# A change to a kernel

A Trainium2 kernel in raw Bass. Each change is traced through the code before it is run; then its result is given, and at the end why.

## The inputs

From the reference program:

~~~python
D_MODEL = 1024
BATCH = 1
SEQ = 256
DEPTH = 2
N_MIXERS = 2
N_RET = (DEPTH + 1) // 2
N_LRU = DEPTH // 2
RET_HEADS = D_MODEL // 256
RET_DK = 256
RET_DV = 2 * RET_DK
RET_QK_W = RET_HEADS * RET_DK
RET_V_W = RET_HEADS * RET_DV
RET_CHUNK = 128
ROPE_BASE = 10000.0
LRU_WIDTH = 1536
LRU_BLOCK = 256
LRU_BLOCKS = LRU_WIDTH // LRU_BLOCK
LRU_CONV = 4
LRU_C = 8.0
D_FF = ((8 * D_MODEL // 3 + 255) // 256) * 256
NORM_EPS = 1e-6
DEPTH_2 = 1
GRID_W = 64
CTX_LEN = 256
D_SSD = D_MODEL
SSD_HEADDIM = 64
SSD_HEADS = D_SSD // SSD_HEADDIM
SSD_GROUPS = 4
SSD_HEADS_PER_GROUP = SSD_HEADS // SSD_GROUPS
SSD_STATE = 128
CONV_W = 5
CHUNK = 128
CONV_DIM = D_SSD + 2 * SSD_GROUPS * SSD_STATE
D_FOURIER = D_MODEL // 2
FOURIER_GROUPS = 4
FOURIER_CH = D_FOURIER // FOURIER_GROUPS
D_MIX = D_SSD + D_FOURIER
D_PROJ = D_SSD + CONV_DIM + 2 * SSD_HEADS + D_FOURIER
N_EXPERT_GROUPS = 4
EXPERTS_PER_GROUP = 8
N_EXPERTS = N_EXPERT_GROUPS * EXPERTS_PER_GROUP
TOP_K_INNER = 2
def setup_inputs(seed=0):
    out = dict(first_inputs(seed))
    for name, value in second_inputs(seed + 1).items():
        if name != "x":
            out[name + "_2"] = value
    return out
def setup_inputs(seed=0):
    import zlib
    import numpy as np
    out = dict(_drawn_inputs(seed))
    spreads = {}
    factors = {'lru_gate_b': 14.461,
     'ctx_2': 4.232,
     'norm1_2': 2.885,
     'conv_b_2': 8.0,
     'd_skip_2': 200.0,
     'ssd_norm_2': 3.546,
     'b_rg_2': 21.957,
     'b_re_2': 18.345,
     'norm2_2': 3.251}
    for name, (base, spread) in spreads.items():
        noise = np.random.default_rng([zlib.crc32(name.encode()), seed]).standard_normal(out[name].shape)
        drawn = base * np.exp(spread * noise) if base else spread * noise
        out[name] = jnp.asarray(drawn.astype(out[name].dtype))
    for name, factor in factors.items():
        out[name] = (out[name] * factor).astype(out[name].dtype)
    return out
~~~

## The kernel

This version passes the check below. Parts that the changes do not touch are left out, as marked.

~~~python
from contextlib import ExitStack
import numpy as np
import concourse.bass as bass
from concourse import mybir
F32 = mybir.dt.float32
F32R = mybir.dt.float32r
I32 = mybir.dt.int32
ALU = mybir.AluOpType
ACT = mybir.ActivationFunctionType
AX_X = mybir.AxisListType.X
P = 128
T = 256
D = 1024
KD = D // P
# ... lines 15 to 18 left out
KL = LW // P
# ... lines 20 to 29 left out
NG, NJ, FE = 4, 8, 512
NE = NG * NJ
KE = FE // P
CAP = 64
# ... lines 34 to 36 left out
CHUNK = BPC * P
# ... lines 38 to 40 left out
STAT, MODB = 6, 7
# ... lines 42 to 132 left out
    for pair in range(SH // 2):
# ... lines 134 to 152 left out
def two_blocks(nc, a, out):
    ctx = ExitStack()
    with ctx:
# ... lines 156 to 161 left out
        def sem(name):
            return ctx.enter_context(nc.semaphore(name))
        ps = ctx.enter_context(nc.psum_tensor("ps", [P, 8, 512], F32))
        base = {}
        ring = [sb(f"ring{s}", [P, UNIT]) for s in range(RING)]
        X = sb("X", [P, KD, T])
        ones = sb("ones", [P, P])
# ... lines 169 to 174 left out
        mod = sb("mod", [P, 6 * KD, 2])
# ... lines 176 to 178 left out
        small = sb("small", [P, 640])
# ... lines 180 to 182 left out
        HM = sb("HM", [P, 2 * KD, T])
        SQ = sb("SQ", [P, KD, T])
        work = sb("work", [P, 13888])
        H, M = HM[:, 0:KD, :], HM[:, KD:2 * KD, :]
# ... lines 187 to 189 left out
        lnb, rstd = lr2[:, 0, :], lr2[:, 1, :]
        def cut(v, *dims):
            if len(dims) == 1:
                return v
            if len(dims) == 2:
                return v.rearrange("p (a b) -> p a b", b=dims[1])
            return v.rearrange("p (a b c) -> p a b c", b=dims[1], c=dims[2])
        def at(off, *dims, of=None):
            return cut((work if of is None else of)[:, off:off + int(np.prod(dims))], *dims)
        def col(name, i=0, n=1, rows=P):
            return vec[0:rows, VOFF[name][0] + i:VOFF[name][0] + i + n]
# ... lines 201 to 229 left out
        sp8, nsp8 = small[:, 96:96 + KL], small[:, 108:108 + KL]
        lsp = at(120, 3, KL, of=small)
# ... lines 232 to 241 left out
        xs_tok, b_tok = at(5632, 4, D), at(9728, 2, KB * P)
# ... lines 243 to 248 left out
        elog, sneg, stot = small[0:ND, 161:162], small[0:ND, 160:161], small[0:ND, 162:163]
        tok6 = at(256, 6, ND, of=small)
        xw = cut(ring[SLOT[DENSE - 1]][:, :], 4, D)
# ... lines 252 to 262 left out
        y_hi, y_lo = over("work", 5632, "y_hi", KX, T), over("work", 7680, "y_lo", KX, T)
        rstd_tok, dev_tok = small[:, 452:454], small[:, 454:456]
        shift_bias = small[:, 456:456 + NG + NE]
        csil_flat = csil[:, :, :].rearrange("p a b -> p (a b)")
# ... lines 267 to 273 stand in the diff
        rt = at(704, 24, 64)
        S2, SGb, SGt = over("work", 2240, "S2", 2, 2, T), at(3264, 2, 2, T), over("work", 4288, "SGt", 2, T)
        xg = at(7504, 2, KD, T)
        gs, hs, hT = at(4800, FE), at(5312, FE), at(6848, KE, P)
        yp_hi, yp_lo = over("work", 5824, "yp_hi", D), over("HM", 0, "yp_lo", D)
        gcol = at(448, 2, 1, of=small)
        slot_full = [sem(f"slot_full{i}") for i in range(RING)]
        x_in = [sem(f"x_in{j}") for j in range(4)]
        first_in = [sem(f"first_in{j}") for j in range(4)]
# ... lines 283 to 285 left out
        s = {n: sem(n) for n in (
            "ld_vec", "rtok_full", "rtok_ready", "g_ready", "gate_hi", "gate_lo",  "ld_glob", "ld_ret", "ld_ssd", "ld_ctx", "ld_wdt", "ld_wfour", "ld_route", "four_hi_ready", "y_hi_ready", "y_lo_ready", "dev_ready", "rtk_ready", "bias_ready",
            "ones_set", "csil_zero", "csil_ready", "w_hi_ready", "w_lo_ready", "chunk_used", "in_hi_ready", "in_lo_ready",
            "sq_ready", "osq_ready", "sum_ready", "silu_ready", "hid_ready", "gy_ready", "pool_ready", "pool_step", "stats_full", "rstd_ready", "scaled_ready", "h_ready", "x_ready", "rope_done",
# ... lines 290 to 293 left out
            "eq_ready", "sel_ready", "gath_full", "xg_ready", "sc_full", "sc_free", "gu_full", "gs_ready",
            "hs_ready", "ht_full", "ht_ready", "y_full", "yp_ready", "ylo_ready", "thi_ready", "gcol_ready", "out_done", "dve_step", "act_step")}
        def bank(t):
            return ps[:, t % ROT, :]
# ... lines 298 to 314 left out
        def await_unit(eng, u):
            if u:
                eng.wait_ge(slot_full[SLOT[u]], 16 * (TURN[u] + (SLOT[u] != 0)))
            else:
                for j in range(4):
                    eng.wait_ge(first_in[j], 16)
        NORMS = [("ret", 0), ("x", 0), ("ffn", 0), ("x", 1), ("lru", 0), ("x", 2), ("ffn", 1), ("x", 3), ("v", 0), ("h", 0),
                 ("h", 1)]
        def await_norm(eng, n):
# ... lines 324 to 332 left out
            else:
                eng.wait_ge(s["h_ready"] if kind == "h" else s["x_ready"], KD * (i + 1))
        block = ctx.enter_context(nc.Block())
        @block.sync
        def _(sp):
            sp.dma_start(vec[:, :], a["vec"]).then_inc(s["ld_vec"], 16)
            for j, piece in enumerate(("x", "w", "x", "w", "x", "x", "w", "w")):
                if piece == "x":
                    n = (0, None, 1, None, 2, 3)[j]
                    sp.dma_start(X[:, 2 * n:2 * n + 2, :], a["x"][:, 2 * n:2 * n + 2, :]).then_inc(x_in[n], 16)
                else:
                    n = (None, 0, None, 1, None, None, 2, 3)[j]
                    part = slice(n * CHUNK, (n + 1) * CHUNK)
                    sp.dma_start(ring[0][:, part], a["dense"][0][:, part]).then_inc(first_in[n], 16)
            for u in range(1, DENSE):
                if TURN[u]:
                    sp.wait_ge(slot_used[SLOT[u]], TURN[u])
                if u == DENSE - 1:
                    await_full(sp, TILE["state", SG_ - 1])
                sp.dma_start(ring[SLOT[u]][:, :], a["dense"][u]).then_inc(slot_full[SLOT[u]], 16)
            def load_expert(n, unit):
                i = EXPERT_SLOT[n]
                sp.dma_start(ring[i][:, :], a["experts"][bass.ds(unit, 1)].rearrange("u p n -> (u p) n")).then_inc(
                    slot_full[i], 16)
            def expert_rest(done):
                with sp.Fori(0, EXPERT_UNITS // RING - 1) as b:
                    for n in range(RING):
                        early = 2 if n == RING - 1 else 1
                        sp.wait_ge(slot_used[EXPERT_SLOT[n]], b + done + (DENSE_USES[EXPERT_SLOT[n]] + early))
                        load_expert(n, b * RING + n + RING)
            for n in range(RING):
                if EXPERT_SLOT[n] == PART_SLOT:
                    sp.wait_ge(s["chunk_used"], CHUNKS)
                else:
                    if EXPERT_SLOT[n] == FOUR_SLOT:
                        sp.wait_ge(s["chunk_used"], MIX0 + FG)
                    sp.wait_ge(slot_used[EXPERT_SLOT[n]], DENSE_USES[EXPERT_SLOT[n]])
                load_expert(n, n)
            expert_rest(0)
            sp.wait_ge(s["route_ready"], 1)
            n_rounds = sp.value_load(rounds[0:1, 0:1], min_val=1, max_val=T // CAP)
            with sp.If(n_rounds > 1):
                with sp.Fori(1, n_rounds) as r:
                    for n in range(RING):
                        early = 1 if n == RING - 1 else 0
# ... lines 378 to 390 stand in the diff
            pool.dma_start(upper[:, :], a["glob"][:, CAP + P:CAP + 2 * P]).then_inc(s["ld_glob"], 16)
            pool.dma_start(wdt[:, :, :], a["wdt"]).then_inc(s["ld_wdt"], 16)
            steps = [0]
            def settle(x):
                x.then_inc(s["pool_step"], 1)
                steps[0] += 1
                pool.wait_ge(s["pool_step"], steps[0])
# ... lines 398 to 421 left out
            for j in range(4):
                c2 = cx[:, 2 * j:2 * j + 2, :]
                pool.tensor_tensor(out=c2, in0=c2, in1=lnb.unsqueeze(1).to_broadcast([P, 2, T]), op=ALU.mult).then_inc(s["ctx_v"], 1)
# ... lines 425 to 436 left out
            for h in range(SH):
# ... lines 438 to 441 left out
                pool.tensor_tensor(out=cut(ce_at[h % 4], 2, T), in0=cut(act2[:, h % 2, :], 2, T), in1=cg, op=ALU.mult).then_inc(
# ... lines 443 to 446 left out
            pool.tensor_tensor(out=SQ[:, 0, :], in0=SQ[:, 0, :], in1=SQ[:, 1, :], op=ALU.add).then_inc(s["sum_ready"], 1)
        @block.tensor
        def _(pe):
            left = []
            def weights(name, i):
                u = UNIT_AT[name, i]
                await_unit(pe, u)
# ... lines 454 to 456 left out
            def mm(o, l, r, start, stop, inc=None):
                i = pe.matmul(o, l, r, start=start, stop=stop)
                if left:
                    assert inc is None
                    i.then_inc(left.pop(), 1)
                elif inc is not None:
                    i.then_inc(inc, 1)
                return i
# ... lines 465 to 527 left out
            def mod_rows(i):
                w = weights("mod", i)
                if i == 0:
                    pe.wait_ge(s["csil_ready"], 1)
                t = TILE["mod", i]
                await_room(pe, t)
                strips = P // STRIP
                for c in range(KD):
                    rows = slice(c % strips * STRIP, (c % strips + 1) * STRIP)
                    mm(bank(t)[rows, :], csil[:, c, :], w[:, c * 512:(c + 1) * 512], c < strips, c >= KD - strips,
                       bank_full[t % ROT] if c == KD - 1 else None)
            def mod_cols(i):
                await_read(pe, TILE["mod", i])
                for m in range(4):
                    n = 2 * (4 * i + m)
                    mm(ps[:, MODB, n:n + 2], act2[:, i % 2, m * P:(m + 1) * P], col("fold", 0, 2), True, True,
                       s["mod_full"] if m == 3 else None)
            def norm_sums(squares):
                for j in range(4):
                    squares(j)
                    for c in (2 * j, 2 * j + 1):
                        mm(ps[:, STAT, 0:T], ones[:, :], SQ[:, c, :], c == 0, c == KD - 1,
                           s["stats_full"] if c == KD - 1 else None)
            def squares_of_input(i):
                return lambda j: pe.wait_ge(s["sq_ready"], 4 * i + j + 1)
            def squares_of_output(i):
                return lambda j: pe.wait_ge(s["osq_ready"], 4 * i + j + 1)
            def next_input(i, name, units):
                if i:
                    chunk_end()
                    norm_sums(squares_of_output(i - 1))
                for u in units:
                    mod_rows(u)
                def after(c):
                    if c == 4:
                        pe.wait_ge(s["sum_ready"], i + 1)
                        mm(ps[:, STAT, 0:T], ones[:, :], sq2[:, 0, :], True, True, s["stats_full"])
# ... lines 565 to 572 left out
            pe.wait_ge(s["ones_set"], 1)
# ... lines 574 to 576 left out
            for tau in range(2):
                mm(ps[:, STAT, T + tau:T + tau + 1], rstd[:, tau * P:(tau + 1) * P], ones[:, 0:1], True, True,
# ... lines 579 to 693 left out
            def both(m):
                t, n = TILE["ssd_xs", m], CHUNK_AT["ssd_xs"][0] + m
                await_room(pe, t)
                if m == KX // 2:
                    await_unit(pe, UNIT_AT["ssd_xs", 1])
# ... lines 699 to 725 left out
            await_unit(pe, UNIT_AT["ssd_xs", 0])
# ... lines 727 to 737 left out
            await_unit(pe, UNIT_AT["ssd_c", 0])
# ... lines 739 to 856 left out
            def logits(j):
                t = TILE["route", 0]
                await_read(pe, TILE["mix_out", j])
                for tau in range(2):
                    for c in (2 * j, 2 * j + 1):
                        last = tau == 1 and c == KD - 1
                        mm(bank(t)[:, tau * 64:tau * 64 + NG + NE], X[:, c, tau * P:(tau + 1) * P], wr[c // 4][:, c % 4, :],
# ... lines 864 to 868 left out
            for b in range(KD * (KX + FG)):
                c, m = ((KX + b // KD) % (KX + FG), b % KD) if b < n_outer else (2 + (b - n_outer) % 6, (b - n_outer) // 6)
                t = TILE["mix_out", m // 2]
                if b == 0:
                    await_unit(pe, UNIT_AT["mix_out", 0])
# ... lines 874 to 899 left out
            for tau in range(2):
                for n, c in enumerate((0, KD - 2, KD - 1)):
                    mm(ps[:, STAT, T + tau:T + tau + 1], SQ[:, c, tau * P:(tau + 1) * P], ones[:, 0:1], n == 0, n == 2,
                       s["rtok_full"] if tau == 1 and n == 2 else None)
            for half in range(2):
                for tau in range(2):
                    tt = TILE["t_tok", 2 * half + tau]
                    await_room(pe, tt)
                    turned(tt, [X[:, 4 * half + c, tau * P:(tau + 1) * P] for c in range(4)])
            t = TILE["route", 1]
            await_room(pe, t)
            pe.wait_ge(s["msk_ready"], 1)
            mm(bank(t)[:, 0:NE], upper[:, :], msk[:, 0, :], True, True)
            mm(bank(t)[:, NE:2 * NE], ones[:, :], msk[:, 0, :], True, False)
            mm(bank(t)[:, NE:2 * NE], upper[:, :], msk[:, 1, :], False, True, bank_full[t % ROT])
# ... lines 915 to 923 stand in the diff
                        mm(o, yp_hi[:, c * P:(c + 1) * P], SGt[:, par, :], True, False)
                        i = mm(o, yp_lo[:, c * P:(c + 1) * P], SGt[:, par, :], False, True)
                    i.then_inc(s["sc_full"], 1)
            def gather(tp, half, first):
                for c in range(4 * half, 4 * half + 4):
                    o = ps[:, first + c % 4 // 2, c % 2 * T:(c % 2 + 1) * T]
# ... lines 930 to 936 left out
            for half in range(2):
                for tau in range(2):
                    await_read(pe, TILE["t_tok", 2 * half + tau])
                if half == 0:
                    pe.wait_ge(s["eq_ready"], 1)
                gather(0, half, GATHER0[half])
            pe.wait_ge(s["route_ready"], 1)
            pe.wait_ge(s["moe_init"], 1)
            n_rounds = pe.value_load(rounds[0:1, 0:1], min_val=1, max_val=T // CAP)
            with pe.Fori(0, n_rounds) as r:
                with pe.Fori(0, EXPERT_UNITS // BODY) as b:
                    turns = r * (EXPERT_UNITS // BODY) + b
                    for n in range(4):
                        pair, tp, par = turns * 4 + n, n // 2, n % 2
                        def await_half(j):
                            i = EXPERT_SLOT[j]
                            pe.wait_ge(slot_full[i], turns * (16 * BODY // RING) + 16 * (DENSE_USES[i] - (i == 0) + n + 1))
                            return ring[i]
                        def release_half(j):
                            left.append(slot_used[EXPERT_SLOT[j]])
# ... lines 957 to 964 stand in the diff
                                    w = await_half(2 * up + c // 4)
                                    if c:
                                        release_half(2 * up)
                                if par == 0 and up == 0:
                                    pe.wait_ge(s["xg_ready"], turns * 16 + (8 * tp + c + 1))
                                for e in range(2):
                                    lo = par * P + e * CAP
                                    mm(ps[e * CAP:(e + 1) * CAP, up, :], xg[:, tp, c, lo:lo + CAP],
# ... lines 973 to 975 left out
                        pe.wait_ge(s["sc_free"], turns * 20 + (5 * n + 5))
                        for tau in range(2):
                            i = pe.transpose(ps[:, 6 + (5 * n + 4) % 2, tau * P:(tau + 1) * P],
                                             SGb[:, tp, tau, par * P:(par + 1) * P], ident[:, :])
                        i.then_inc(s["sc_full"], 1)
                        pe.wait_ge(s["sel_ready"], turns * 2 + (tp + 2))
                        gather(1 - tp, par, 2)
                        pe.wait_ge(s["hs_ready"], pair + 1)
                        for c in range(KE):
                            i = pe.transpose(ps[:, 0, c * P:(c + 1) * P], hs[:, c * P:(c + 1) * P], ident[:, :])
                        i.then_inc(s["ht_full"], 1)
                        pe.wait_ge(s["ht_ready"], pair + 1)
                        for c in range(KE):
# ... lines 989 to 992 left out
                            for half in range(2):
                                for e in range(2):
                                    lo = (2 * e + c % 2) * D + half * 512
# ... lines 996 to 1004 stand in the diff
            steps = [0]
            def fn(o, i, f, inc=None, **kw):
                x = act.activation(o, i, f, **kw)
                if inc is not None:
                    x.then_inc(inc, 1)
                return x
            def settle(x):
                x.then_inc(s["act_step"], 1)
                steps[0] += 1
                act.wait_ge(s["act_step"], steps[0])
            def read(t, o, f=ACT.Copy, cols=512, **kw):
                await_full(act, t)
                fn(o, bank(t)[:, 0:cols], f, bank_read[t % ROT], **kw)
            def pairs(v, j):
                return v[:, 2 * j:2 * j + 2, :].rearrange("p a b -> p (a b)")
            def squares(src, ready):
                for j in range(4):
                    ready(j)
                    fn(pairs(SQ, j), pairs(src, j), ACT.Square, s["sq_ready"])
            def inv_rms(n):
                act.wait_ge(s["stats_full"], n + 1)
                if n:
                    await_norm(act, n - 1)
                settle(fn(lnb[:, :], ps[:, STAT, 0:T], ACT.Ln, scale=1.0 / D, bias=col("eps")))
                fn(rstd[:, :], lnb[:, :], ACT.Exp, s["rstd_ready"], scale=-0.5)
            def next_input(i, name, units):
                first = CHUNK_AT[name][0]
                if i:
                    inv_rms(2 * i - 1)
                for j in range(4):
                    for c in (2 * j, 2 * j + 1):
                        if i:
                            act.wait_ge(s["x_ready"], KD * (i - 1) + c + 1)
                        else:
                            act.wait_ge(x_in[j], 16)
                        fn(in_hi[:, c, :], X[:, c, :], ACT.Identity, s["in_hi_ready"], scale=col("norm_g", 2 * i * KD + c))
                        if i == 0 and c == 2 * j and j < 3:
                            weights_hi(j + 1)
                    fn(pairs(sq2, j), pairs(X, j), ACT.Square, s["sq_ready"])
# ... lines 1044 to 1048 left out
                inv_rms(2 * i)
            def mod_read(i):
                if i >= 2:
                    act.wait_ge(s["mod_full"], i - 1)
                read(TILE["mod", i], act2[:, i % 2, :])
            def mixer_out(name, before=None):
                for j in range(4):
# ... lines 1056 to 1059 left out
                    fn(pairs(SQ, j), bank(t), ACT.Square, s["osq_ready"])
                    fn(pairs(M, j), bank(t), ACT.Copy, bank_read[t % ROT])
            def x_after(i):
                return lambda j: act.wait_ge(s["x_ready"], KD * i + 2 * j + 2)
            chunk = [0]
            def weights_hi(upto):
                for n in range(chunk[0], upto):
                    u, lo = CHUNK_UNIT[n]
                    if u:
                        await_unit(act, u)
                    else:
                        act.wait_ge(first_in[n], 16)
# ... lines 1072 to 1077 left out
                    fn(part_hi(n)[:, :], ring[SLOT[u]][:, lo:lo + CHUNK], ACT.Copy, s["w_hi_ready"])
                chunk[0] = max(chunk[0], upto)
            def input_hi(i):
                for c in range(KD):
# ... lines 1082 to 1087 stand in the diff
            fn(csil[:, :, 0:2], cut(col("c", 0, 2 * KD), KD, 2), ACT.Silu, s["csil_ready"])
            for j in range(8):
                weights_hi(chunks_by("ret_g", j))
                await_read(act, TILE["g", j])
                fn(pairs(sg, j), pairs(sg, j), ACT.Silu, s["g_ready"])
            for j in range(8):
                h, tau = divmod(j, 2)
                weights_hi(chunks_by("ret_v", h))
                if j == 0:
                    act.wait_ge(s["rtok_ready"], 1)
                    act.wait_ge(s["lsp_dve"], 1)
                    fn(lsp[:, 0, :], lsp[:, 0, :], ACT.Exp, s["lsp_act"], scale=-1.0)
                if j == 2:
                    act.wait_ge(s["lsp_dve"], 2)
                    fn(lsp[:, 2, :], lsp[:, 1, :], ACT.Ln, s["lsp_act"])
                read(TILE["v", j], v[:, tau, h * DV:(h + 1) * DV], ACT.Identity, scale=rtok[:, tau:tau + 1])
# ... lines 1104 to 1107 left out
            def gate_hi(h):
                for tau in range(2):
                    await_read(act, TILE[f"t{h}", tau])
                    part = slice(tau * P, (tau + 1) * P)
                    fn(sg_hi[:, 4 * h:4 * h + 4, part], sg[:, 4 * h:4 * h + 4, part], ACT.Copy, s["gate_hi"])
            def deviation(h):
                for j in (2 * h, 2 * h + 1):
                    act.wait_ge(s["omv_ready"], j + 1)
                    fn(osd[:, j:j + 1], omv[:, j, 1:2], ACT.Sqrt, s["osd_ready"], bias=col("eps"))
# ... lines 1117 to 1121 left out
            def context_hi(j):
                act.wait_ge(s["ctx_v"], j + 1)
                act.wait_ge(s["coef_ready"], 1)
                for c in (2 * j, 2 * j + 1):
                    fn(cx[:, c, :], cx[:, c, :], ACT.Identity, s["ctx_w"], scale=coef[:, 0, c:c + 1], bias=mod[:, c, 1:2])
                act.wait_ge(s["ctx_w"], 2 * j + 2)
                for c in (2 * j, 2 * j + 1):
                    fn(ctx_hi[:, c, :], cx[:, c, :], ACT.Copy, s["ctx_hi_ready"])
            def ffn(layer):
                for j in range(KF // 2):
                    weights_hi(chunks_by(f"ffn_in{layer}", 2 * j))
                    if layer and j == 4:
                        act.wait_ge(s["ctx_full"], 1)
                        fn(lnb, ps[:, STAT, T:2 * T], ACT.Sqrt, s["ctx_dev"], scale=1.0 / D, bias=col("eps"))
# ... lines 1136 to 1165 left out
            for n in range(KL // 2):
                for gate in range(2):
                    t = TILE["lru_gate", 2 * n + gate]
                    await_full(act, t)
                    for m in range(2):
                        i = 2 * n + m
                        o = (r_tiles(i) if gate == 0 else li[:, i:i + 1, :]).rearrange("p a b -> p (a b)")
                        fn(o, bank(t)[:, m * T:(m + 1) * T], ACT.Sigmoid, bank_read[t % ROT] if m == 1 else None,
                           bias=col("lgate_b", gate * KL + i))
# ... lines 1175 to 1177 left out
            for n in range(3):
                for i in range(4 * n, 4 * n + 4):
                    fn(la[:, i, :], r_tiles(i)[:, 0, :], ACT.Exp, s["a_ready"] if i % 4 == 3 else None,
                       scale=nsp8[:, i:i + 1])
# ... lines 1182 to 1185 left out
                for i in range(4 * n, 4 * n + 4):
                    fn(r_tiles(i)[:, 0, :], r_tiles(i)[:, 0, :], ACT.Tanh, s["th_ready"] if i % 4 == 3 else None,
                       scale=sp8[:, i:i + 1])
# ... lines 1189 to 1203 left out
            def square_of(j):
                act.wait_ge(s["x_ready"], KD * 3 + 2 * j + 2)
                fn(pairs(sq2, j), pairs(X, j), ACT.Square, s["sq_ready"])
            def center(t, dsts, kinds):
                await_full(act, t)
                for n, (o, m) in enumerate(zip(dsts, kinds)):
                    fn(o, bank(t)[:, n * T:(n + 1) * T], ACT.Identity, s["center_ready"], scale=col("conv_w", CPAD * 16 + m),
                       bias=col("conv_b", m))
            def center_both(m):
                t = TILE["ssd_xs", m]
                await_full(act, t)
                fn(xs_both(m), cut(bank(t), 2, T), ACT.Identity, s["center_ready"], scale=col("conv_w", CPAD * 16 + m),
                   bias=col("conv_b", m))
# ... lines 1217 to 1359 left out
            inv_rms(9)
            fn(dev_tok, vec[:, 0:2], ACT.Sqrt)
            weights_hi(MIX0 + 4)
            for c in range(KX):
                act.wait_ge(s["h_ready"], c + 1)
                fn(y_hi[:, c, :], xs_lat[:, c, :], ACT.Copy, s["y_hi_ready"])
                if c in (1, 3):
                    weights_hi(MIX0 + 5 + c // 2)
            for j in range(4):
                weights_hi(min(CHUNKS, MIX0 + 10 + j))
                await_read(act, TILE["mix_out", j])
                fn(pairs(SQ, j), pairs(X, j), ACT.Square, s["sq_ready"])
            act.wait_ge(s["rtok_full"], 2)
            fn(dev_tok, ps[:, STAT, T:T + 2], ACT.Sqrt, s["dev_ready"], scale=1.0 / D, bias=col("eps"))
            def token_rows(j):
# ... lines 1375 to 1378 left out
                half, tau = j // 2, j % 2
                fn(t_hi[:, tau, half * 512:(half + 1) * 512], bank(t), ACT.Copy, s["thi_ready"], scale=rstd_tok[:, tau:tau + 1])
# ... lines 1381 to 1388 left out
            def gathered(tp, half, first, count):
                for n in range(2):
                    act.wait_ge(s["gath_full"], count + (n + 1))
                    for m in range(2):
                        c = 4 * half + 2 * n + m
                        fn(xg[:, tp, c, :], ps[:, first + n, m * T:(m + 1) * T], ACT.Identity, s["xg_ready"],
                           scale=coef[:, 2, c:c + 1], bias=mod[:, 3 * KD + c, 0:1])
# ... lines 1396 to 1398 left out
            n_rounds = act.value_load(rounds[0:1, 0:1], min_val=1, max_val=T // CAP)
            with act.Fori(0, n_rounds) as r:
                with act.Fori(0, EXPERT_UNITS // BODY) as b:
                    turns = r * (EXPERT_UNITS // BODY) + b
                    for n in range(4):
                        pair, tp, par = turns * 4 + n, n // 2, n % 2
                        act.wait_ge(s["gu_full"], pair * 2 + 1)
                        fn(gs, ps[:, 0, :], ACT.Silu, s["gs_ready"])
                        act.wait_ge(s["ht_full"], pair + 1)
                        fn(hT[:, :, :].rearrange("p a b -> p (a b)"), ps[:, 0, :], ACT.Copy, s["ht_ready"])
# ... lines 1409 to 1415 stand in the diff
        def _(dve):
            steps = [0]
            def settle(x):
                x.then_inc(s["dve_step"], 1)
                steps[0] += 1
                dve.wait_ge(s["dve_step"], steps[0])
            def tt(o, x, y, op, inc=None):
                i = dve.tensor_tensor(out=o, in0=x, in1=y, op=op)
                if inc is not None:
                    i.then_inc(inc, 1)
                return i
# ... lines 1427 to 1431 left out
            def stt(o, x, sc, y, op0, op1, inc=None):
                i = dve.scalar_tensor_tensor(out=o, in0=x, scalar=sc, in1=y, op0=op0, op1=op1)
                if inc is not None:
                    i.then_inc(inc, 1)
                return i
            MUL, ADD, SUB, MAX, EQ = ALU.mult, ALU.add, ALU.subtract, ALU.max, ALU.is_equal
            def log1p_begin(w, o):
                settle(ts(w, w, 1.0, SUB))
                settle(stt(o, w, 0.0, w, EQ, ADD))
                settle(dve.reciprocal(o, o))
            def log1p_end(e, w, l, x, o):
                settle(tt(o, o, e, MUL))
                settle(tt(o, o, l, MUL))
                settle(stt(w, w, 0.0, e, EQ, MUL))
                settle(tt(o, o, w, ADD))
                settle(stt(o, x, 0.0, o, MAX, ADD))
            chunk = [0]
            def weights_lo(upto):
                for n in range(chunk[0], upto):
                    u, lo = CHUNK_UNIT[n]
                    dve.wait_ge(s["w_hi_ready"], n + 1)
                    tt(part_lo(n)[:, :], ring[SLOT[u]][:, lo:lo + CHUNK], part_hi(n)[:, :].bitcast(F32), SUB,
                       s["w_lo_ready"])
                chunk[0] = max(chunk[0], upto)
            def normed(n, src, dst, gain=None):
                dve.wait_ge(s["rstd_ready"], n + 1)
                for c in range(KD):
                    if gain is None:
                        tt(dst(c), src(c), rstd[:, :], MUL, s["scaled_ready"])
                    else:
                        stt(dst(c), src(c), gain(c), rstd[:, :], MUL, MUL, s["h_ready"])
            rstd2 = rstd[:, :].unsqueeze(1).to_broadcast([P, 2, T])
            def scaled_output(j):
                m2 = M[:, 2 * j:2 * j + 2, :]
                settle(tt(m2, m2, rstd2, MUL))
            def residual(i, j):
                for c in (2 * j, 2 * j + 1):
                    stt(X[:, c, :], M[:, c, :], gain_of(2 * i + 1)(c), X[:, c, :], MUL, ADD, s["x_ready"])
# ... lines 1470 to 1486 left out
            dve.memset(ones[:, :], 1.0).then_inc(s["ones_set"], 1)
# ... lines 1488 to 1576 left out
            def ffn(layer):
                for j in range(KF // 2):
# ... lines 1579 to 1583 left out
                    if layer and j == 5:
                        dve.wait_ge(s["ctx_dev"], 1)
                        dve.reciprocal(lnb, lnb).then_inc(s["ctx_rstd"], 1)
# ... lines 1587 to 1764 left out
            def masked(g):
# ... lines 1766 to 1769 left out
                bk, o = bank(t), cbx[:, g % 2]
# ... lines 1771 to 1837 left out
            def first_max(o, x, top, tmp, n):
                settle(reduce(top, x, MAX))
                settle(tt(o, x, wide(top, n), EQ))
                settle(tt(o, o, col("desc", NJ - n, n).unsqueeze(1).to_broadcast([P, 2, n]), MUL))
# ... lines 1842 to 1845 left out
            def r2n(i, n):
                return cut(rt[:, i, 0:2 * n], 2, n)
# ... lines 1848 to 1850 left out
            tt(r2n(0, NG), lg, wide(top, NG), SUB, s["exp_arg"])
            pick = rt[:, 16, 0:64].rearrange("p (t j g) -> p t j g", t=2, g=NG)
            le = logits[:, :, NG:NG + NE].rearrange("p t (g j) -> p t j g", g=NG)
# ... lines 1854 to 1857 left out
            for tau in range(2):
                i = reduce(ls[:, tau, :], pick[:, tau], ADD)
            settle(i)
            first_max(o1, ls, r2(9), tmp, NJ)
            settle(stt(ls2, o1, -3.0e38, ls, MUL, ADD))
            first_max(o2, ls2, r2(10), tmp, NJ)
            tt(r2(13), r2(10), r2(9), SUB, s["exp_arg"])
            settle(tt(r2n(11, NJ), o1, o2, ADD))
            for tau in range(2):
                i = tt(cut(msk[:, tau, :], NG, NJ), og[:, tau, :].unsqueeze(2).to_broadcast([P, NG, NJ]),
                       r2n(11, NJ)[:, tau:tau + 1, :].to_broadcast([P, NG, NJ]), MUL,
                       s["msk_ready"] if tau == 1 else None)
            def token_rest(j):
                t = TILE["t_tok", j]
                dve.wait_ge(s["thi_ready"], j + 1)
                half, tau = j // 2, j % 2
                part = slice(half * 512, (half + 1) * 512)
                stt(t_lo[:, tau, part], bank(t), rstd_tok[:, tau:tau + 1], t_hi[:, tau, part].bitcast(F32), MUL, SUB,
# ... lines 1876 to 1881 left out
            stt(pos1[:, :, :], cut(bank(t)[:, 0:2 * NE], 2, NE), 1.0, msk[:, :, :], ADD, MUL, bank_read[t % ROT])
            await_read(dve, t)
            pP = posP[:, 0:NE // 4, :].rearrange("p a (t e) -> p t a e", t=2)
            gP = gateP[:, 0:NE // 4, :].rearrange("p a (t e) -> p t a e", t=2)
            for tau in range(2):
# ... lines 1887 to 1897 stand in the diff
                pc, gc = whole(posP, lo), whole(gateP, lo)
                sel = cut(S2[:, tp, :, :].rearrange("p a b -> p (a b)"), 8, CAP)
                tt(sel, iota8, pc, EQ, s["eq_ready"])
                dve.wait_ge(s["eq_ready"], count)
                tt(cut(SGb[:, tp, :, :].rearrange("p a b -> p (a b)"), 8, CAP), sel.bitcast(F32), gc, MUL, s["sel_ready"])
            tt(cut(S2[:, 0, :, :].rearrange("p a b -> p (a b)"), 8, CAP), iota8, whole(posP, 0), EQ, s["eq_ready"])
# ... lines 1904 to 1906 left out
            settle(reduce(r2(12), r2n(1, NG), ADD))
            settle(ts(r2(15), r2(14), 1.0, ADD))
# ... lines 1909 to 1913 left out
            settle(tt(r2n(21, NJ), r2n(19, NJ), r2n(20, NJ), ADD))
            for tau in range(2):
                i = tt(cut(gw[:, tau, :], NG, NJ), og[:, tau, :].unsqueeze(2).to_broadcast([P, NG, NJ]),
# ... lines 1917 to 1919 left out
            settle(reduce(rt[:, 22, 0:1], ps[:, STAT, T:T + NE], MAX))
            for tau in range(2):
                i = ts(gP[:, tau], cut(gw[:, tau, :], NE // 4, 4), 1.0, MUL)
            settle(i)
            ts(posP[:, NE // 4, :], posP[:, 0, :], float(CAP), SUB)
            settle(dve.tensor_copy(gateP[:, NE // 4, :], gateP[:, 0, :]))
            settle(ts(rt[:, 22, 1:2], rt[:, 22, 0:1], float(CAP), ALU.is_gt, 1.0, ADD))
            for n in range(2, T // CAP):
                settle(stt(rt[:, 22, 1:2], rt[:, 22, 0:1], float(CAP * n), rt[:, 22, 1:2], ALU.is_gt, ADD))
# ... lines 1929 to 1931 left out
            dve.wait_ge(s["eq_ready"], 1)
            tt(cut(SGb[:, 0, :, :].rearrange("p a b -> p (a b)"), 8, CAP),
               cut(S2[:, 0, :, :].rearrange("p a b -> p (a b)"), 8, CAP).bitcast(F32), whole(gateP, 0), MUL, s["sel_ready"])
            dve.memset(yp_hi[:, :].bitcast(F32), 0.0).then_inc(s["yp_ready"], 1)
# ... lines 1936 to 1942 stand in the diff
                    turns = r * (EXPERT_UNITS // BODY) + b
                    for n in range(4):
                        pair, tp, par = turns * 4 + n, n // 2, n % 2
                        if par == 0:
                            select(b * 16 + 8 * tp + 8, 1 - tp, turns * 2 + (tp + 2))
                        scatter_add(turns * 20, 5 * n)
                        dve.wait_ge(s["gs_ready"], pair + 1)
                        dve.wait_ge(s["gu_full"], pair * 2 + 2)
                        tt(hs, gs, ps[:, 1, :], MUL, s["hs_ready"])
                        dve.wait_ge(s["sc_full"], turns * 20 + (5 * n + 5))
# ... lines 1953 to 1970 stand in the diff
    if n * UNIT != x.shape[1]:
        x = np.concatenate([x, np.zeros((P, n * UNIT - x.shape[1]), x.dtype)], 1)
    return x.reshape(P, n, UNIT).transpose(1, 0, 2)
def _blocks(w, tiles=None):
# ... lines 1975 to 1995 left out
def _constants():
# ... lines 1997 to 2021 left out
    glob = np.concatenate([np.tile(np.arange(CAP, dtype=f), (P, 1)), np.eye(P, dtype=f),
                           np.triu(np.ones((P, P), f), 1)], 1)
# ... lines 2024 to 2103 left out
~~~

## The check

Each version is built for the chip and then run in the instruction-level simulator with its race detector on. The run must end, and the outputs must be finite and agree with the reference within bounds. A version can fail by a data race, a semaphore race, a deadlock, NaN or inf, wrong values, a read of memory that it has not written, or a refusal by the build. The simulator fills memory that was never written with NaN and refuses most reads of bytes that still belong to an earlier tile. The race detector takes semaphore waits and drains, with what follows from them, as order. Queue order serves between TensorE's matmuls and transposes, except in the row-tile case below; on another engine it does not order a compute instruction's write after an earlier compute instruction's read, whatever the distance. It also counts as data races, when nothing orders them, two engines on one PSUM bank and 32-partition quadrant, reads included; two matmuls from different row tiles of one tiling mode into one bank and quadrant; and two Pool instructions in which different Q7 cores both read or both write the same 16 partitions, the cores being counted from each operand's start partition. A wait on an engine's compute instruction covers its earlier compute instructions. Most reads of SBUF or PSUM bytes last written under another tensor's name are refused, padding included.

## Change 1, to the kernel above

~~~diff
--- before.py
+++ after.py
@@ -267,7 +267,6 @@
         wdt_flat = wdt[:, :, :].rearrange("p a b -> p (a b)")
         wr = [cut(x[:, 0:4 * (NG + NE)], 4, NG + NE) for x in (csil_flat, wdt_flat)]
         t_hi, t_lo = over("HM", KD * T, "t_hi", 2, D), over("work", 11600, "t_lo", 2, D)
-        macc = SQ
         logits = at(288, 2, NG + NE)
         posP, gateP = at(7360, NE // 4 + 1, 8), at(7432, NE // 4 + 1, 8)
         msk, gw, pos1 = at(512, 2, NE), at(576, 2, NE), at(640, 2, NE)
@@ -378,13 +377,13 @@
                         sp.wait_ge(slot_used[EXPERT_SLOT[n]], r * (EXPERT_UNITS // RING) + (DENSE_USES[EXPERT_SLOT[n]] + early))
                         load_expert(n, n)
                     expert_rest(r * (EXPERT_UNITS // RING))
-            sp.wait_ge(s["h_ready"], KD * 2)
-            sp.dma_start(out, H).then_inc(s["out_done"], 16)
-            sp.wait_ge(s["out_done"], 16)
+            for j in range(4):
+                sp.wait_ge(s["h_ready"], KD + 2 * j + 2)
+                sp.dma_start(out[:, 2 * j:2 * j + 2, :], H[:, 2 * j:2 * j + 2, :]).then_inc(s["out_done"], 16)
+            sp.wait_ge(s["out_done"], 64)
         @block.gpsimd
         def _(pool):
-            for j in range(4):
-                pool.wait_ge(first_in[j], 16)
+            await_unit(pool, 2)
             pool.dma_start(cst[:, :], a["ret_cst"]).then_inc(s["ld_ret"], 16)
             pool.dma_start(iota[:, :], a["glob"][:, 0:CAP]).then_inc(s["ld_glob"], 16)
             pool.dma_start(ident[:, :], a["glob"][:, CAP:CAP + P]).then_inc(s["ld_glob"], 16)
@@ -915,9 +914,15 @@
             pe.wait_ge(s["dev_ready"], 1)
             mm(ps[:, STAT, T:T + NE], ones[:, :], msk[:, 0, :], True, False)
             mm(ps[:, STAT, T:T + NE], ones[:, :], msk[:, 1, :], False, True, s["count_full"])
-            def scatter(use0, n0, par):
+            def scatter(use0, n0, par, end=False):
                 for part in range(4):
-                    pe.wait_ge(s["sc_free"], use0 + (n0 + max(part, 1) + 1))
+                    if end and part % 2 == 0:
+                        pe.wait_ge(s["ylo_ready"], n_rounds * NE + part // 2)
+                        pe.wait_ge(s["yp_ready"], n_rounds * NE + part // 2)
+                    if end and part > 1:
+                        pe.wait_ge(s["x_ready"], KD * 4 + 2 * (part - 1))
+                    else:
+                        pe.wait_ge(s["sc_free"], use0 + (n0 + max(part, 1) + 1))
                     for m in range(2):
                         c = 2 * part + m
                         o = ps[:, 6 + (n0 + part) % 2, m * T:(m + 1) * T]
@@ -957,8 +962,8 @@
                         release_half(5)
                         for up in range(2):
                             if up:
-                                pe.wait_ge(s["yp_ready"], pair + 1)
-                                pe.wait_ge(s["ylo_ready"], pair + 1)
+                                pe.wait_ge(s["yp_ready"], pair * 2 + 1)
+                                pe.wait_ge(s["ylo_ready"], pair * 2 + 1)
                                 scatter(turns * 20, 5 * n, 1 - par)
                             for c in range(KD):
                                 if c % 4 == 0:
@@ -996,9 +1001,7 @@
                                     mm(ps[e * CAP:(e + 1) * CAP, 4 + half, :], hT[:, c, e * CAP:(e + 1) * CAP],
                                        w[:, lo:lo + 512], c == 0, c == KE - 1,
                                        s["y_full"] if e == 1 and c == KE - 1 and half == 1 else None)
-            pe.wait_ge(s["ylo_ready"], n_rounds * (NE // 2) + 1)
-            pe.wait_ge(s["yp_ready"], n_rounds * (NE // 2) + 1)
-            scatter(n_rounds * (5 * NE // 2), 0, 1)
+            scatter(n_rounds * (5 * NE // 2), 0, 1, True)
             norm_sums(squares_of_input(7))
         @block.scalar
         def _(act):
@@ -1082,6 +1085,8 @@
                     act.wait_ge(s["h_ready"], KD * i + c + 1)
                     fn(in_hi[:, c, :], H[:, c, :], ACT.Copy, s["in_hi_ready"])
                 act.wait_ge(s["in_lo_ready"], KD * (i + 1))
+            act.wait_ge(s["ones_set"], 1)
+            fn(small[:, 501:502], ones[:, 0:1], ACT.Identity)
             act.wait_ge(s["ld_vec"], 16)
             next_input(0, "ret_g", ())
             act.wait_ge(s["csil_zero"], 1)
@@ -1409,7 +1414,9 @@
                         gathered(1 - tp, par, 2, turns * 8 + (2 * n + 4))
                         act.wait_ge(s["y_full"], pair + 1)
                         act.wait_ge(s["gcol_ready"], pair + 1)
-                        fn(yp_hi[:, :], ps[:, 4:6, :].rearrange("p a b -> p (a b)"), ACT.Copy, s["yp_ready"], scale=gcol[:, par, :])
+                        for half in range(2):
+                            fn(yp_hi[:, half * 512:(half + 1) * 512], ps[:, 4 + half, :], ACT.Copy, s["yp_ready"],
+                               scale=gcol[:, par, :])
             squares(X, x_after(4))
             inv_rms(10)
         @block.vector
@@ -1887,11 +1894,13 @@
                 i = ts(pP[:, tau], cut(pos1[:, tau, :], NE // 4, 4), 1.0, SUB)
             settle(i)
             iota8 = iota[:, :].unsqueeze(1).to_broadcast([P, 8, CAP])
-            def scatter_add(use0, n0):
+            def scatter_add(use0, n0, end=False):
                 for part in range(4):
                     dve.wait_ge(s["sc_full"], use0 + (n0 + part + 1))
-                    m2 = macc[:, 2 * part:2 * part + 2, :]
-                    tt(m2, m2, cut(ps[:, 6 + (n0 + part) % 2, :], 2, T), ADD, s["sc_free"])
+                    for m in range(2):
+                        c = 2 * part + m
+                        stt(X[:, c, :], ps[:, 6 + (n0 + part) % 2, m * T:(m + 1) * T], mod[:, 5 * KD + c, 0:1], X[:, c, :], MUL,
+                            ADD, s["x_ready"] if end else s["sc_free"] if m else None)
             def whole(x, lo):
                 return x.rearrange("p a b -> p (a b)")[:, bass.ds(lo, 8)].unsqueeze(2).to_broadcast([P, 8, CAP])
             def select(lo, tp, count):
@@ -1936,7 +1945,6 @@
             dve.memset(yp_lo[:, :].bitcast(F32), 0.0).then_inc(s["ylo_ready"], 1)
             dve.memset(SGt[:, 0, :].bitcast(F32), 0.0).then_inc(s["sc_free"], 1)
             dve.memset(SGt[:, 1, :].bitcast(F32), 0.0).then_inc(s["sc_free"], 1)
-            dve.memset(macc[:, :, :], 0.0)
             n_rounds = dve.value_load(rounds[0:1, 0:1], min_val=1, max_val=T // CAP)
             with dve.Fori(0, n_rounds) as r:
                 with dve.Fori(0, EXPERT_UNITS // BODY) as b:
@@ -1953,18 +1961,16 @@
                         weighted = ps[:, 6 + (5 * n + 4) % 2, 0:T]
                         dve.tensor_reduce(gcol[:, par, :], weighted, AX_X, ADD).then_inc(s["gcol_ready"], 1)
                         ts(SGt[:, par, :], weighted, 0.0, ALU.is_gt, inc=s["sc_free"])
-                        dve.wait_ge(s["yp_ready"], pair + 2)
-                        stt(yp_lo[:, :], ps[:, 4:6, :].rearrange("p a b -> p (a b)"), gcol[:, par, :], yp_hi[:, :].bitcast(F32), MUL, SUB,
-                            s["ylo_ready"])
+                        for half in range(2):
+                            part = slice(half * 512, (half + 1) * 512)
+                            dve.wait_ge(s["yp_ready"], pair * 2 + (2 + half))
+                            stt(yp_lo[:, part], ps[:, 4 + half, :], gcol[:, par, :], yp_hi[:, part].bitcast(F32), MUL, SUB,
+                                s["ylo_ready"])
                 dve.wait_ge(s["sel_ready"], (r + 1) * (NE // 4) + 1)
                 ts(posP.rearrange("p a b -> p (a b)"), posP.rearrange("p a b -> p (a b)"), float(CAP), SUB,
                    inc=s["moe_init"])
                 dve.wait_ge(s["moe_init"], r + 2)
-            scatter_add(n_rounds * (5 * NE // 2), 0)
-            dve.wait_ge(s["sc_free"], n_rounds * (5 * NE // 2) + 6)
-            for c in range(KD):
-                stt(X[:, c, :], macc[:, c, :], mod[:, 5 * KD + c, 0:1], X[:, c, :], MUL, ADD,
-                    s["x_ready"])
+            scatter_add(n_rounds * (5 * NE // 2), 0, True)
             normed(10, lambda c: X[:, c, :], lambda c: H[:, c, :], lambda c: col("final", c))
 def _units(x):
     n = -(-x.shape[1] // UNIT)
~~~

### Trace

1. Hunks in order.
- `macc = SQ` is removed.
- The output DMA is split into four, on `h_ready` and `out_done`.
- The Pool start wait becomes `await_unit(pool, 2)`.
- `scatter` gains `end`, with waits on `ylo_ready`, `yp_ready` and `x_ready`; PSUM banks 6 and 7.
- The in-loop waits become `pair * 2 + 1`.
- The two final PE waits are dropped and the last call passes `True`.
- ACT gains a read of `ones` into `small[:, 501:502]`.
- `yp_hi` and `yp_lo` are written in halves from banks 4 and 5.
- `scatter_add` adds into `X` through `mod[:, 5 * KD + c, 0:1]`.
- The `macc` memset and the tail (`sc_free` wait plus eight `stt`) are dropped.

2. Output DMA. `normed(10)` raises `h_ready` from 8 to 16, one per chunk. The waits are 10, 12, 14 and 16, each covering chunks 2j and 2j+1. The final wait of 64 equals four full increments of 16, so no partial count can satisfy it.

3. Pool start. `await_unit(pool, 2)` waits on `slot_full[SLOT[2]]`, raised by a DMA that the sync queue issues without needing Pool. The Pool DMAs that follow write `cst`, `iota`, `ident`, `upper` and `wdt`, not ring data. The old `first_in` waits guarded no operand of theirs.

4. ACT warm-up. `ones` is written by `dve.memset(ones[:, :], 1.0)`, which raises `ones_set`, and ACT waits for it. Column 501 lies past `shift_bias` (456 to 491) and inside 640. Other users of that column would be in left-out lines.

5. Halves of `yp`. Does each count still match? The memsets give 1 on each semaphore, and each pair adds 2. At pair 0 PE waits 1, at pair 7 it waits 15 = 1 + 14, at pair 15 it waits 31. DVE waits `pair * 2 + 2` for half 0 and `+ 3` for half 1, which are exactly ACT's two increments. While ACT reads bank 5, DVE reads bank 4, which ACT has finished. PE rewrites banks 4 and 5 only after the next pair's `ylo_ready` wait. ACT's overwrite of `yp_hi` follows `y_full`, which PE raises after the scatter that read it. The halves hold.

6. Scatter into `X` inside the loop. `stt` takes one PSUM tensor, one SBUF tensor and a `[P, 1]` scalar, all from partition 0; the Trainium skill's PSUM page allows one PSUM tensor input on VectorE, so it is legal. `sc_free` rises once per part, on m = 1, which covers m = 0. Pair n adds 4 + 1, so the start of pair n+1 waits `5(n+1) + 2`, all of pair n; the read-modify-write of `X` is therefore ordered through `sc_free`, PE and `sc_full`. Earlier readers of `X` (the PE transposes and logits, the ACT squares) precede PE's `sc_full`, which follows `xg_ready` from ACT. The first pass adds zeros from the memsets. Multiplying each partial by the gate instead of the sum gives the same value apart from rounding.

7. End scatter, counts for one round. There are 16 pairs, so `ylo_ready` ends at 33. Part 0 waits 32 (first half of the last pair, columns 0 to 511, chunks 0 to 3) and part 2 waits 33. Parts 0 and 1 wait `sc_free` 82 = 2 + 80. Part 2 (bank 6) waits `x_ready` 34, meaning both reads of part 0; part 3 (bank 7) waits 36, meaning part 1. No cycle arises, since DVE part k needs only `sc_full` of part k.

8. What follows on PE: `norm_sums(squares_of_input(7))`. It writes `ps[:, STAT, 0:T]` with `STAT = 6`, the bank of end parts 0 and 2. Is DVE's read of part 2 finished by then? PE's last `x_ready` wait is 36, which covers parts 0 and 1 only. The remaining guard is `pe.wait_ge(s["sq_ready"], 4 * i + j + 1)`, which for j = 0 is 29.

9. The chain behind 29. ACT runs `squares(X, x_after(4))`; for j = 0 it waits `x_ready` 32 + 2 = 34, which is chunks 0 and 1, i.e. part 0. For j = 1 it waits 36. So PE's first four norm matmuls into bank 6 (chunks 0 to 3) are ordered after `x_ready` 36 at most. Part 2's two `stt` reads of bank 6 raise `x_ready` to 37 and 38; only j = 2 waits for 38.

10. Could another edge order them? In the old tail DVE waited `sc_free` `+ 6`, so every scatter bank had been read before the first `x_ready` past 32; then `sq_ready` 29 implied bank 6 was free. That block is gone. The other PE waits before `norm_sums` (`ylo_ready`, `yp_ready`) come from DVE work earlier than the end scatter. DVE's part 2 itself waits only for `sc_full` of part 2. Nothing orders PE's j = 0 write with it.

11. The overlap is both by bank and by bytes: the matmul with `c == 0` starts columns 0 to 255 of bank 6, and part 2, m = 0 reads exactly those columns. The Trainium skill's PSUM page says a TensorE write and a VectorE access in one bank and quadrant raise a collision, so m = 1 at columns 256 to 511 conflicts as well. If PE won, chunk 4 would also take wrong values, but the missing order comes first.

12. Weighing. The counts, the halves and the accumulation into `X` hold. The finding is the reuse of bank 6 as `STAT` after a guard that now covers only parts 0 and 1. It is unordered in every run, so the race detector should report PE's norm matmul against DVE's end `stt` of part 2.

Verdict before the run: it fails with a data race (chance of passing: 5 in 100).

### Result

The version failed with a data race.

~~~text
PsumBankConflict: PSUM bank conflict (core 0): PE WRITE(ps) and the earlier DVE READ(ps) both use PSUM bank 6, partitions 0-31, and nothing orders them: the earlier instruction is DVE instruction #1169 and engine PE is only synchronized with DVE instructions through #1167.
Prior Instruction I-13042 : DVE TensorScalarPtr out=[dt.float32@X_set+1280:[[2048, 128], [1, 256]]] in=[dt.float32@ps_set+3328:[[4096, 128], [1, 256]], dt.float32@mod_set+90:[[96, 128], [1, 1]], dt.float32@X_set+1280:[[2048, 128], [1, 256]]] op0=AluOpType.mult reverse0=False op1=AluOpType.add reverse1=False apply_transpose=False is_tensor_scalar_addr=False is_scalar_tensor_tensor=True is_tensor_tensor_scan=False negate_second_output=False  update:S[x_ready]++1
Current Instruction I-9196 :  PE Matmult wait:S[sq_ready]>=29 out=[dt.float32@ps_set+3072:[[4096, 128], [1, 256]]] in=[dt.float32@SQ_set:[[2048, 128], [1, 256]], dt.float32@ones_set:[[128, 128], [1, 128]]] start_tensor_calc=True stop_tensor_calc=False tile_size=(128, 128) tile_position=(0, 0) 
~~~

## Trying a fix

Steps 8 to 11 found this fault. DVE #1169 is end part 2's read for chunk 5 (`X_set+1280`, `ps_set+3328`); #1167 is chunk 3, `x_ready` 36. The PE matmul behind `sq_ready` 29 opens bank 6 and needs `x_ready` 38.

~~~diff
--- before.py
+++ after.py
@@ -1003,4 +1003,5 @@
                                        s["y_full"] if e == 1 and c == KE - 1 and half == 1 else None)
             scatter(n_rounds * (5 * NE // 2), 0, 1, True)
+            pe.wait_ge(s["x_ready"], KD * 4 + 6)
             norm_sums(squares_of_input(7))
         @block.scalar
~~~

The new wait for 38 covers both end part 2 reads of bank 6 before PE starts the sums there. Part 3 uses bank 7, which those sums leave alone. DVE needs only scatters that PE has already issued to reach 38, so no cycle arises. The halves' counts and the output DMA recount correctly. The remaining risk is a later fault that this one hid, or one in a left-out line. Chance of passing: 91 in 100.

The patched version passed the check.

The run confirms that the added wait closes the conflict and that no other fault in the simulator hid behind it; the version was not run on a chip. It cures the fault: 38 is exactly where part 2 ends, and part 3 may still overlap. It gives up only the overlap of the first norm sums with part 2's adds. Placing these sums and ACT's read in bank 0, free after PE's `ht_ready` wait, would likely also do.

## Why change 1 failed

The check's rule decides: two engines with nothing ordering them may not use one PSUM bank and quadrant. Before the change, DVE's tail waited for `sc_free` at `+ 6` ahead of the eight adds, so every scatter bank had been read before the first signal that ACT's squares need. The Trainium skill's PSUM page says such an overlap raises `PSUM_COLLISION` and corrupts reads, so on a chip the result can be wrong; that was not run.

The trace in hindsight. The forecast before the failing run was right, and steps 8 and 9 decided it; step 10 named the removed `+ 6` wait. One sentence of step 10 is false: `yp_ready` does not come from DVE work, since after DVE's memset ACT's copies raise it. Those copies also precede the end scatter's reads, so the conclusion stands. Step 3 rests on the left-out `SLOT` and `TURN` tables, and step 4 left other users of column 501 open. The patched version keeps both lines and passed, which settles them for the simulator. Step 11 noted that m = 1 conflicts as well, and that is the pair the message names. Its wrong-value case for chunk 4 shares the cause.

To carry over. When a change folds a final accumulate into its consumer, so that its signals rise part by part instead of after all parts, check each later access by another engine to a PSUM bank and quadrant those parts used: a wait on the first parts' results does not cover the reads of the later ones.
